# A change to a kernel

A Trainium2 kernel in raw Bass. Each change is traced through the code before it is run; then its result is given, and at the end why.

## The inputs

From the reference program:

~~~python
D_MODEL = 1024
BATCH = 1
SEQ = 512
DEPTH = 1
N_MIXERS = 4
N_SSD_LAYERS = (DEPTH + N_MIXERS - 1) // N_MIXERS
N_GLA_LAYERS = (DEPTH + N_MIXERS - 2) // N_MIXERS
N_RWKV_LAYERS = (DEPTH + N_MIXERS - 3) // N_MIXERS
N_S5_LAYERS = (DEPTH + N_MIXERS - 4) // N_MIXERS
DEEPNORM_ALPHA = (2 * DEPTH) ** 0.25
DEEPNORM_BETA = (8 * DEPTH) ** -0.25
LN_EPS = 1e-5
RMS_EPS = 1e-5
SSD_D_INNER = 2 * D_MODEL
SSD_HEAD_DIM = 64
SSD_N_HEADS = SSD_D_INNER // SSD_HEAD_DIM
SSD_N_GROUPS = 4
SSD_D_STATE = 128
SSD_CONV = 4
SSD_CHUNK = 64
SSD_CONV_DIM = SSD_D_INNER + 2 * SSD_N_GROUPS * SSD_D_STATE
SSD_IN_DIM = SSD_D_INNER + SSD_CONV_DIM + SSD_N_HEADS
GLA_N_HEADS = 4
GLA_D_K = D_MODEL // 2
GLA_D_V = D_MODEL
GLA_GATE_RANK = 16
GLA_TAU = 16.0
GLA_CHUNK = 64
GLA_IN_DIM = 2 * GLA_D_K + 2 * GLA_D_V + GLA_GATE_RANK
RWKV_HEAD_DIM = 64
RWKV_N_HEADS = D_MODEL // RWKV_HEAD_DIM
RWKV_DECAY_LORA = 64
RWKV_A_LORA = 64
RWKV_GATE_LORA = 160
RWKV_GN_EPS = 64e-5
TOP_K = 2
~~~

## The kernel

This version passes the check below. Parts that the changes do not touch are left out, as marked.

~~~python
from contextlib import ExitStack
import numpy as np
import concourse.bass as bass
from concourse import mybir
F32 = mybir.dt.float32
F32R = mybir.dt.float32r
I32 = mybir.dt.int32
ALU = mybir.AluOpType
ACT = mybir.ActivationFunctionType
AX = mybir.AxisListType
ds = bass.ds
P = 128
D = 1024
T = 512
DC = D // P
TT = T // P
G = 4
HG = 8
HD = 64
NS = 128
DI = 2048
GW = DI // G
NTAP = 4
XBC = 2
NT = XBC + GW // P
ZT = GW // P
COL_X, COL_B, COL_C, COL_DT = DI, 2 * DI, 2 * DI + G * NS, 2 * DI + 2 * G * NS
E = 16
EG = 4
ROUNDS = T // P
ALPHA = 2.0 ** 0.25
EPS = 1e-5
MU = DC + DC // 2
CONSTS = 17
RING = 4
AHEAD = 8
DUMP = T
BLOCKS = ROUNDS * E
def build(nc, x, c, ada_w, ada_b, ln1_g, ln1_b, ln2_g, ln2_b, w_in, conv_w, conv_b, dt_bias, a_log,
          d_skip, norm_g, w_out, w_up, w_down, router_w, router_b, out):
    ctx = ExitStack()
    with ctx:
        def space(stack, name, words, dtype):
            whole = stack.enter_context(nc.sbuf_tensor(name, [P, words], dtype))
            top = [0]
            def place(n, at=None):
                if at is None:
                    at = top[0]
                    top[0] += n
                assert at + n <= words, (name, at + n)
                return whole[:, at:at + n]
            place.top = top
            return place
        def sem(name):
            return ctx.enter_context(nc.semaphore(name))
        place = space(ctx, "both", 10126 + 1 + TT, F32)
        ident = place(P)
        ones = place(P)
        causal = place(P)
        before = place(P)
        iota = place(P)
        taps = place(120).rearrange("p (k j) -> p k j", k=5)
        normg = place(16)
        dskip = place(16)
        ccol = place(DC)
        cact = place(DC)
        modc = place(16)
        onep = place(4)
        gmask = place(4)
        every8 = place(HG)
        earlier, later = (place(16).rearrange("p (e j) -> p e j", e=4) for _ in range(2))
        epsc = place(1)
        dtb = place(1)
        aneg = place(1)
        tok = place(TT * 96).rearrange("p (c s h) -> p c s h", c=TT, s=3)
        elast = place(HG * G * TT).rearrange("p (j n) -> p j n", j=HG)
        oacc = place(TT * D).rearrange("p (t n) -> p t n", t=TT)
        st6 = place(12 * TT).rearrange("p (t s n) -> p t s n", t=TT, s=2)
        mv = place(2 * TT).rearrange("p (t n) -> p t n", t=TT)
# ... lines 80 to 85 left out
        both = place
        nblk_i = ctx.enter_context(nc.sbuf_tensor("nblk_i", [1, 2], I32))
        h2d = nc.dram_tensor("h2d", (T + P, D), F32).ap()
        ysum = nc.dram_tensor("ysum", (T + P, D), F32).ap()
        half = ExitStack()
        place = space(half, "early", 8 * D, F32)
# ... lines 92 to 94 left out
        place = space(half, "ssd_r", 2 * DC * T + 4 * D + 2 * 4 * T + G * T + HG, F32R)
# ... lines 96 to 100 left out
        place = space(half, "ssd", 23724, F32)
# ... lines 102 to 128 left out
        acc = place(D)
        ada = place(2 * D).rearrange("p (s n) -> p s n", s=2)
        hraw = ada.rearrange("p s (h t) -> p (s h) t", h=2)
        squares = [ebc[:, 0, :], ebc[:, 1, :]] + [mh[:, i].rearrange("p c t -> p (c t)") for i in range(2)]
        accA = place(2 * D, state_at)
# ... lines 134 to 140 left out
        place = space(half, "moe", 20480, F32)
# ... lines 142 to 164 left out
        def r4(w, n=E):
            m0[0] += w * n
            return both(w * n, m0[0] - w * n)
# ... lines 168 to 172 left out
        place = space(half, "moe_r", 21200, F32R)
# ... lines 174 to 178 left out
        whi = place(TT * E).rearrange("p (t e) -> p t e", t=TT)
        place = space(half, "moe_i", BLOCKS + 1 + 2, I32)
        idx = place(BLOCKS + 1)
        gix = place(1)
        six = place(1)
        half.close()
        ps = ctx.enter_context(nc.psum_tensor("ps", [P, 8, 512], F32))
        bank = lambda i: ps[:, i, :]
        bank4 = lambda i: ps[:, i, :].rearrange("p (c t) -> p c t", c=4)
        def sems(names):
            return [sem(n) for n in names.split()]
        ld_c, ld_small, ld_x, ld_wdt, ld_b0, ld_bg, ld_x2, ld_ln, ld_r, ld_out = sems("ld_c ld_small ld_x ld_wdt ld_b0 ld_bg ld_x2 ld_ln ld_r ld_out")
        s_const, s_cact, s_acc0, s_adaA, s_modp, s_modc, s_rowp, s_rowc = sems("s_const s_cact s_acc0 s_adaA s_modp s_modc s_rowp s_rowc")
        s_xtp, s_hraw, s_hinh, s_hinl, s_hinv = sems("s_xtp s_hraw s_hinh s_hinl s_hinv")
        s_dth, s_dtl, s_dtp, s_dtv, s_pre, s_prea = sems("s_dth s_dtl s_dtp s_dtv s_pre s_prea")
        s_tokp, s_tok, s_elp, s_el = sems("s_tokp s_tok s_elp s_el")
        s_uh, s_ul, s_unit = sems("s_uh s_ul s_unit")
        s_cv0, s_tap, s_cv, s_silu, s_gtap, s_zc, s_zs = sems("s_cv0 s_tap s_cv s_silu s_gtap s_zc s_zs")
        s_cb, s_cbm, s_btr, s_btok, s_xtr, s_xdt, s_xw, s_gc = sems("s_cb s_cbm s_btr s_btok s_xtr s_xdt s_xw s_gc")
        s_st, s_stu, s_stm = sems("s_st s_stu s_stm")
        s_abc, s_seg, s_dec, s_e, s_m, s_ch = sems("s_abc s_seg s_dec s_e s_m s_ch")
        s_y, s_y1, s_yz, s_sq, s_sqs, s_ms = sems("s_y s_y1 s_yz s_sq s_sqs s_ms")
        s_var, s_sqrt, s_rs, s_yh, s_yl = sems("s_var s_sqrt s_rs s_yh s_yl")
        s_out, s_oacc, s_adau, s_bc, s_bcu, s_accz = sems("s_out s_oacc s_adau s_bc s_bcu s_accz")
        s_n, s_fold, s_var1, s_sd1, s_shift, s_nrm, s_om, s_gain, s_done = sems("s_n s_fold s_var1 s_sd1 s_shift s_nrm s_om s_gain s_done")
        s_h2m, s_h2f, s_x1p, s_zero = sems("s_h2m s_h2f s_x1p s_zero")
        s_h2t, s_h2tc, s_lg, s_mx, s_ex, s_mask, s_pos, s_nblk = sems("s_h2t s_h2tc s_lg s_mx s_ex s_mask s_pos s_nblk")
        s_wh, s_wl, s_wu = sems("s_wh s_wl s_wu")
        s_tab, s_tabc, s_sel, s_idxp, s_idx, s_gix, s_six, s_ready = sems("s_tab s_tabc s_sel s_idxp s_idx s_gix s_six s_ready")
        ld_zero, ld_h2, ld_g, ld_sc = sems("ld_zero ld_h2 ld_g ld_sc")
        s_xgt, s_xeh, s_xel, s_gate, s_hid, s_hp, s_hTh, s_hTl, s_ye = sems("s_xgt s_xeh s_xel s_gate s_hid s_hp s_hTh s_hTl s_ye")
        ld_adaA = [sem(f"ld_adaA{i}") for i in range(DC)]
        ld_ada = [sem(f"ld_ada{i}") for i in range(2)]
        ld_u = [sem(f"ld_u{i}") for i in range(2)]
        ld_y = [sem(f"ld_y{i}") for i in range(TT)]
        ld_w = [sem(f"ld_w{i}") for i in range(RING)]
        rows_bank = lambda t: 4 - 2 * (t % 2)
        x_banks = (0, 6, 7, 1)
        ctx.enter_context(nc.allow_non_contiguous_dma("columns of a few constants"))
        block = ctx.enter_context(nc.Block())
        def groups(run, body, last):
            with run.Fori(0, G - 1) as g:
                body(g)
            last(G - 1)
        ZU, XU, OU = ZT, NT, 4
        TU = ZU + XU + OU
        assert XU % 2 == 0 and TU % 2 == 0 and ZU % 2 == 0
        def unit_z(g, i):
            return TU * g + (XU + i)
        def unit_x(g, i):
            return i if isinstance(g, int) and g == 0 else TU * g + (i - TU + XU + ZU)
        def unit_o(g, q, last):
            return TU * g + (XU + ZU + (0 if last else XU) + q)
        def moe_unit(b, i, first=False):
            return AHEAD + i if first else MU * b + (AHEAD + i - 4)
        def moe_loads(b, i, first=False):
            return 16 * (i // RING + 1) if first else 16 * (MU // RING) * b + 16 * (i // RING)
        @block.sync
        def _(sp):
            sp.dma_start(ccol, c.rearrange("a (p k) -> p (a k)", k=DC)).then_inc(ld_c, 16)
            adaA_v = ada_w.rearrange("l (p k) n -> p (l k) n", k=DC)
            for k in range(DC):
                sp.dma_start(adaA[k], adaA_v[:, k, 0:2 * D]).then_inc(ld_adaA[k], 16)
                if k == 0:
                    sp.wait_ge(s_acc0, 1)
                    sp.dma_start(accA[0:1, :], ada_b[0:1, 0:2 * D]).then_inc(ld_b0, 16)
            for t in range(TT):
                sp.dma_start(oacc[:, t, :], x[0, t * P:(t + 1) * P, :]).then_inc(ld_x, 16)
            w_v = w_in.rearrange("l (k p) n -> p (l k) n", p=P)
            def load_tile(u, slot, col):
                if not (isinstance(u, int) and u < 2):
                    sp.wait_ge(s_ul, u - 1)
                sp.dma_start(stage[:, slot, :].rearrange("p (k n) -> p k n", k=DC), w_v[:, :, ds(col, P)]).then_inc(ld_u[slot], 16)
            def load_x(g, i):
                load_tile(unit_x(g, i), i % 2, g * NS + (COL_B, COL_C)[i] if i < XBC else g * GW + (COL_X + (i - XBC) * P))
            for i in range(NT):
                load_x(0, i)
            wo_v = w_out.rearrange("l (g k p) n -> p (l g) k n", p=P, k=4)
            def ada_piece(g, k):
                sp.wait_ge(s_adau, DC * g + max(k, 1))
                sp.dma_start(ada[:, k % 2, :], adaA_v[:, k, ds(g * D + 2 * D, D)]).then_inc(ld_ada[k % 2], 16)
            def turn(g, last):
                load_z = lambda i: load_tile(unit_z(g, i), i % 2, g * GW + i * P)
                load_z(0)
                load_z(1)
                sp.wait_ge(s_accz, g + 1)
                sp.dma_start(acc[0:1, :], ada_b[0:1, ds(g * D + 2 * D, D)]).then_inc(ld_bg, 16)
                ada_piece(g, 0)
                ada_piece(g, 1)
# ... lines 268 to 271 left out
                def load_o(q):
                    sp.wait_ge(s_ul, unit_o(g, q, last) - 1)
                    sp.dma_start(stage[:, q % 2, :].rearrange("p (k n) -> p k n", k=4),
                                 wo_v[:, ds(g, 1), :, q * 256:(q + 1) * 256].rearrange("p a k n -> p (a k) n")).then_inc(ld_u[q % 2], 16)
# ... lines 276 to 301 left out
            def load_up(e, i):
                sp.dma_start(ring[:, i % RING, :], up_v[ds(e, 1), :, i, :].rearrange("a p n -> p (a n)")).then_inc(ld_w[i % RING], 16)
            def load_down(e, j):
                sp.dma_start(ring[:, j % RING, :].rearrange("p (k n) -> p k n", k=2),
                             dn_v[ds(e, 1), :, 2 * j:2 * j + 2, :].rearrange("a p k n -> p (a k) n")).then_inc(ld_w[j % RING], 16)
            for i in range(RING - 1):
                load_up(0, i)
            for t in range(TT):
                sp.wait_ge(s_h2f, t + 1)
                sp.dma_start(h2d[t * P:(t + 1) * P, :], oacc[:, t, :]).then_inc(ld_h2, 16)
            sp.wait_ge(s_lg, TT)
            load_up(0, RING - 1)
# ... lines 314 to 345 left out
        def _(pool):
            pool.memset(ones, 1.0).then_inc(s_const, 1)
            pool.memset(epsc, EPS).then_inc(s_const, 1)
            pool.memset(onep, 1.0).then_inc(s_const, 1)
            pool.iota(iota, pattern=[[1, P]], base=0, channel_multiplier=0, allow_small_or_imprecise_dtypes=True).then_inc(s_const, 1)
            pool.iota(dumpc, pattern=[[0, 1]], base=DUMP, channel_multiplier=1, allow_small_or_imprecise_dtypes=True).then_inc(s_const, 1)
            pool.iota(tokc, pattern=[[P, TT]], base=-DUMP, channel_multiplier=1, allow_small_or_imprecise_dtypes=True).then_inc(s_const, 1)
            pool.wait_ge(s_const, 6)
            pool.memset(onep[:, 1:2], 0.0).then_inc(s_const, 1)
            sel_of = lambda out, op, base, pattern, cm: pool.affine_select(out=out, in_=ones[:, 0:out.free_size()], compare_op=op, fill=0.0, base=base, pattern=pattern, channel_multiplier=cm)
            sel_of(causal, ALU.is_ge, 0, [[1, P]], -1).then_inc(s_const, 1)
            sel_of(before, ALU.is_ge, -1, [[1, P]], -1).then_inc(s_const, 1)
            sel_of(ident, ALU.is_equal, 0, [[1, P]], -1).then_inc(s_const, 1)
            sel_of(gmask, ALU.is_ge, 0, [[-HG, G]], 1).then_inc(s_const, 1)
            sel_of(earlier, ALU.is_ge, -1, [[1, 4], [-1, 4]], 0).then_inc(s_const, 1)
            sel_of(later, ALU.is_ge, -1, [[-1, 4], [1, 4]], 0).then_inc(s_const, 1)
            pool.wait_ge(s_const, 11)
            pool.affine_select(out=gmask, in_=gmask, compare_op=ALU.is_ge, fill=0.0, base=HG - 1,
                               pattern=[[HG, G]], channel_multiplier=-1).then_inc(s_const, 1)
            pool.memset(halves[0:2, :], 1.0).then_inc(s_const, 1)
            pool.wait_ge(s_const, 15)
            pool.affine_select(out=halves[0:2, :], in_=halves[0:2, :], compare_op=ALU.is_ge, fill=0.0, base=0,
                               pattern=[[1, P]], channel_multiplier=-HD).then_inc(s_const, 1)
            pool.wait_ge(s_const, 16)
            pool.affine_select(out=halves[0:2, :], in_=halves[0:2, :], compare_op=ALU.is_ge, fill=0.0, base=HD - 1,
                               pattern=[[-1, P]], channel_multiplier=HD).then_inc(s_const, 1)
            def unit_low(u, slot):
                pool.wait_ge(s_uh, u + 1)
                pool.tensor_tensor(wsplit[:, slot, 1, :], stage[:, slot, :], wsplit[:, slot, 0, :].bitcast(F32), ALU.subtract).then_inc(s_ul, 1)
            pool.wait_ge(s_dth, 1)
            pool.tensor_tensor(dtsplit[1], wdt, dtsplit[0].bitcast(F32), ALU.subtract).then_inc(s_dtl, 1)
            for k in range(0, DC, 2):
                pool.wait_ge(s_hinh, k + 1)
                pool.tensor_tensor(hin[:, 1, k, :], hraw[:, k % 4, :], hin[:, 0, k, :].bitcast(F32), ALU.subtract).then_inc(s_hinl, 1)
            unit_low(0, 0)
            unit_low(1, 1)
            pool.wait_ge(s_xtp, DC)
            pool.memset(oacc, 0.0).then_inc(s_zero, 1)
            pool.memset(acc, 0.0).then_inc(s_accz, 1)
            pool.wait_ge(s_zero, 1)
            pool.dma_start(ysum[T:T + P, :], oacc[:, 1, :]).then_inc(ld_sc, 16)
            for i in range(2, XU):
                unit_low(i, i % 2)
            def decayed_c(g, h):
                pool.wait_ge(s_e, HG * g + h + 2)
                if h >= 4:
                    pool.wait_ge(s_y, 4 * g + (h - 4) // 2 + 1)
                pool.tensor_tensor(ch[:, h % 4, :], cT[:, P:], ebc[:, h % 2, P:], ALU.mult).then_inc(s_ch, 1)
            def turn(g, last):
                heads_after = {1: (0, 1), 2: (2,), 3: (3,), 4: (4, 5), 5: (6, 7)}
                for i in range(TU - (XU if last else 0)):
                    unit_low(TU * g + (XU + i), i % 2)
                    for h in heads_after.get(i, ()):
                        decayed_c(g, h)
                    if i == (5 if last else 7):
# ... lines 401 to 407 left out
            def fold_rows():
                pool.wait_ge(ld_ln, 16 * 2)
                pool.wait_ge(s_bcu, 2 * 3 + 1)
                pool.tensor_tensor(rowtmp, lnr[:, 1, :], modr[:, 2, :], ALU.mult).then_inc(s_fold, 1)
                pool.wait_ge(s_fold, 1)
                pool.tensor_tensor(modr[:, 1, :], rowtmp, modr[:, 1, :], ALU.add).then_inc(s_fold, 1)
                pool.tensor_tensor(modr[:, 2, :], lnr[:, 0, :], modr[:, 2, :], ALU.mult).then_inc(s_fold, 1)
# ... lines 415 to 423 left out
            def gather(n):
                pool.wait_ge(s_idx, n + 1)
                if not (isinstance(n, int) and n == 0):
                    pool.wait_ge(s_xgt, 2 * n)
                pool.tensor_copy(gix, idx[:, ds(n, 1)]).then_inc(s_gix, 1)
                pool.wait_ge(s_gix, n + 1)
                pool.sem_inc(s_ready, 1)
                pool.indirect_dma_start(xg, None, h2d, bass.IndirectOffsetOnAxis(ap=gix, axis=0),
                                        bounds_check=T + P - 1, oob_is_err=False).then_inc(ld_g, 16)
            def select(n):
                pool.wait_ge(s_idxp, n)
                pool.tensor_copy(tabc, tab[:, :, ds(n, 1), :].rearrange("p t a c -> p t (a c)")).then_inc(s_tabc, 1)
                pool.wait_ge(s_tabc, n + 1)
                pool.sem_inc(s_ready, 1)
                for t in range(TT):
                    op = pool.tensor_scalar(sel[:, t, :], iota, tabc[:, t, 3:4].bitcast(F32), None, ALU.is_equal)
                op.then_inc(s_sel, 1)
            def widen(n, count):
                cols = (slice(None), slice(None), ds(n * (D // E), D // E))
                row = lambda a: lnr[:, a:a + 1, ds(n * (D // E), D // E)].broadcast_to([P, TT, D // E])
                pool.tensor_tensor(x1[cols], xt[cols], row(0), ALU.mult).then_inc(s_x1p, 1)
                pool.wait_ge(s_x1p, 2 * count + 1)
                pool.tensor_tensor(x1[cols], x1[cols], row(1), ALU.add).then_inc(s_x1p, 1)
            def scatter(n, rows):
                pool.wait_ge(ld_sc, 16 * n + 16)
                pool.tensor_copy(six, idx[:, ds(n, 1)]).then_inc(s_six, 1)
                pool.wait_ge(s_ye, n + 2)
                pool.wait_ge(s_six, n + 1)
                pool.sem_inc(s_ready, 1)
                pool.indirect_dma_start(ysum, bass.IndirectOffsetOnAxis(ap=six, axis=0), rows, None,
                                        bounds_check=T + P - 1, oob_is_err=True, compute_op=ALU.add).then_inc(ld_sc, 16)
# ... lines 455 to 470 left out
            def gated(t):
                pool.wait_ge(ld_y[t], 16)
                pool.tensor_tensor(ytok[:, t, :], ytok[:, t, :], modr[:, 3, :], ALU.mult).then_inc(s_om, 1)
            def gain(t):
                pool.wait_ge(s_nrm, TT + t + 1)
                pool.tensor_tensor(xt[:, t, :], xt[:, t, :], lnr2[:, 0, :], ALU.mult).then_inc(s_gain, 1)
# ... lines 477 to 485 left out
        def _(act):
# ... lines 487 to 494 left out
            act.wait_ge(ld_c, 16)
            act.activation(cact, ccol, ACT.Silu).then_inc(s_cact, 1)
            def unit_high(u, slot, nth):
                act.wait_ge(ld_u[slot], 16 * nth)
                if not (isinstance(u, int) and u < 2):
                    act.wait_ge(s_unit, u - 1)
                act.activation(wsplit[:, slot, 0, :], stage[:, slot, :], ACT.Identity).then_inc(s_uh, 1)
# ... lines 502 to 505 left out
            for k in range(DC):
                act.wait_ge(s_hraw, k + 1)
                act.activation(hin[:, 0, k, :], hraw[:, k % 4, :], ACT.Identity).then_inc(s_hinh, 1)
            unit_high(0, 0, 1)
            unit_high(1, 1, 1)
# ... lines 511 to 516 left out
            def turn_unit(g, i):
                unit_high(TU * g + (XU + i), i % 2, TU // 2 * g + (XU // 2 + i // 2 + 1))
            def conv0(g, i):
                act.wait_ge(s_unit, unit_x(g, i) + 1)
                if i == 0:
                    act.wait_ge(s_gtap, 3 * g + 3)
                if i >= 2 or not (isinstance(g, int) and g == 0):
                    act.wait_ge(s_silu, NT * g + i - 1)
                act.activation(conv[:, i % 2, :], bank(i % 2), ACT.Identity, bias=gtaps[:, 4, i:i + 1],
                               scale=gtaps[:, 3, i:i + 1]).then_inc(s_cv0, 1)
            def silu(g, i):
                act.wait_ge(s_cv, NT * g + i + 1)
                to = bT if i == 0 else cT if i == 1 else xT[:, i - XBC, :]
                act.activation(to, conv[:, i % 2, :], ACT.Silu).then_inc(s_silu, 1)
            def zcopy(g, i):
                act.wait_ge(s_unit, unit_z(g, i) + 1)
                act.activation(yT[:, i, :], bank(i % 2), ACT.Identity).then_inc(s_zc, 1)
            def exps(g, h):
                act.wait_ge(s_seg, HG * g + h + 1)
                act.activation(seg[:, h % 2], seg[:, h % 2], ACT.Exp).then_inc(s_dec, 1)
                if h >= 2:
                    act.wait_ge(s_ch, HG * g + h - 1)
                act.activation(ebc[:, h % 2, :], bank(2 + h % 2), ACT.Exp).then_inc(s_e, 1)
            def square(g, q):
                act.wait_ge(s_yz, 4 * g + q + 1)
                if q == 0:
                    act.wait_ge(s_ch, HG * g + HG)
                act.activation(squares[q], yT[:, q, :], ACT.Square).then_inc(s_sq, 1)
# ... lines 545 to 621 left out
            act.wait_ge(s_zero, 1)
            act.dma_start(h2d[T:T + P, :], oacc[:, 0, :]).then_inc(ld_zero, 16)
            for t in range(TT):
                act.dma_start(ysum[t * P:(t + 1) * P, :], oacc[:, 1, :]).then_inc(ld_zero, 16)
            groups(act, lambda g: turn(g, False), lambda g: turn(g, True))
            def router_rows(t):
                for j in range(2):
                    act.wait_ge(s_h2t, 2 * t + j + 1)
                    if t >= 2:
                        act.wait_ge(s_lg, t - 1)
                    act.activation(h2T[t % 2][:, 4 * j:4 * j + 4, :], bank4(rows_bank(t) + j), ACT.Identity).then_inc(s_h2tc, 1)
            def normalise(t, n):
                act.wait_ge(s_var1, n + 1)
                act.activation(rstd[:, t:t + 1], mv[:, t, 1:2], ACT.Sqrt, bias=epsc).then_inc(s_sd1, 1)
                act.wait_ge(s_shift, n + 1)
                act.activation(xt[:, t, :], xt[:, t, :], ACT.Identity, bias=shift[:, t:t + 1], scale=rstd[:, t:t + 1]).then_inc(s_nrm, 1)
            def high(b, i, first=False):
                u = moe_unit(b, i, first)
                act.wait_ge(ld_w[i % RING], moe_loads(b, i, first))
                if not (first and i < RING):
                    act.wait_ge(s_wu, u - RING + 1)
                act.activation(wr[:, i % RING, 0, :], ring[:, i % RING, :], ACT.Identity).then_inc(s_wh, 1)
# ... lines 644 to 654 left out
            def rows_high(n, j):
                act.wait_ge(s_xgt, 2 * n + j + 1)
                act.activation(xe[:, 0, 4 * j:4 * j + 4, :], bank4(4 + j), ACT.Identity).then_inc(s_xeh, 1)
            def hidden_high(n, j, to):
                act.wait_ge(s_hp, 2 * n + j + 3)
                act.activation(to[:, 0, 4 * j:4 * j + 4, :], bank4(4 + j), ACT.Identity).then_inc(s_hTh, 1)
            def gates(b, u):
                act.wait_ge(s_wu, u)
                for j in range(2):
                    act.activation(sgate[:, j * 512:(j + 1) * 512], bank(j), ACT.Silu).then_inc(s_gate, 1)
            def evacuate(n, u, to, first_bank):
                act.wait_ge(s_wu, u)
                act.activation(to.rearrange("p (n f) -> p n f", n=2), ps[:, first_bank:first_bank + 2, :], ACT.Identity,
                               scale=wslot[:, ds(n, 1)]).then_inc(s_ye, 1)
# ... lines 669 to 702 left out
            final = act.value_load(nblk_i[0:1, 1:2], min_val=E - 1, max_val=BLOCKS - 1)
            with act.Fori(1, final) as b:
                moe(b, False, False)
            moe(final, False, True)
            high(final + 1, 3)
            evacuate(final, moe_unit(final + 1, RING), ylast, 0)
            for t in range(TT):
                normalise(t, TT + t)
        @block.vector
        def _(dve):
            for s in (s_oacc, s_var, s_stu, s_adau, s_yl, s_bcu):
                dve.sem_inc(s, 1)
            dve.memset(accA, 0.0).then_inc(s_acc0, 1)
            dve.memset(acg.bitcast(F32), 0.0)
            dve.wait_ge(s_cact, 1)
            dve.wait_ge(ld_b0, 16)
            for k in range(DC):
                dve.wait_ge(ld_adaA[k], 16)
                if k:
                    dve.wait_ge(s_adaA, k)
                dve.scalar_tensor_tensor(accA, adaA[k], cact[:, k:k + 1], accA, ALU.mult, ALU.add).then_inc(s_adaA, 1)
            dve.wait_ge(s_rowp, 3)
            dve.tensor_copy(taps, ps[:, 0, 0:120].rearrange("p (k j) -> p k j", k=5)).then_inc(s_rowc, 1)
            dve.tensor_copy(normg, ps[:, 0, 128:144]).then_inc(s_rowc, 1)
            dve.tensor_copy(dskip, ps[:, 0, 192:208]).then_inc(s_rowc, 1)
            dve.wait_ge(s_modp, 1)
            dve.tensor_copy(modc[:, 0:DC], ps[:, 0, 160:160 + DC]).then_inc(s_modc, 1)
            dve.tensor_scalar(modc[:, DC:], ps[:, 0, 160 + DC:160 + 2 * DC], 1.0, None, ALU.add).then_inc(s_modc, 1)
            dve.wait_ge(s_modc, 2)
            def hin_low(k):
                dve.wait_ge(s_hinh, k + 1)
                dve.tensor_tensor(hin[:, 1, k, :], hraw[:, k % 4, :], hin[:, 0, k, :].bitcast(F32), ALU.subtract).then_inc(s_hinv, 1)
            for k in range(DC):
                dve.wait_ge(s_xtp, k + 1)
                if k >= 4:
                    dve.wait_ge(s_hinv if k % 2 else s_hinl, k // 2 - 1)
                dve.tensor_scalar(hraw[:, k % 4, :], bank(1 + k % 7), modc[:, DC + k:DC + k + 1], modc[:, k:k + 1],
                                  ALU.mult, ALU.add).then_inc(s_hraw, 1)
                if k >= 2 and k % 2 == 0:
                    hin_low(k - 1)
            hin_low(DC - 1)
            def xbc_taps(g):
                dve.tensor_copy(gtaps[:, :, 0:1], taps[:, :, ds(g + 16, 1)]).then_inc(s_gtap, 1)
                dve.tensor_copy(gtaps[:, :, 1:2], taps[:, :, ds(g + 20, 1)]).then_inc(s_gtap, 1)
                dve.tensor_copy(gtaps[:, :, 2:NT], taps[:, :, ds(4 * g, 4)]).then_inc(s_gtap, 1)
                dve.wait_ge(s_gtap, 3 * g + 3)
            def xbc_tile(g, i):
                dve.wait_ge(s_cv0, NT * g + i + 1)
                for n, k in enumerate((2, 1, 0)):
                    s = NTAP - 1 - k
                    if n:
                        dve.wait_ge(s_tap, 2 * (NT * g + i) + n)
                    op = dve.scalar_tensor_tensor(conv[:, i % 2, s:], ps[:, i % 2, 0:T - s], gtaps[:, k, i:i + 1],
                                                  conv[:, i % 2, s:], ALU.mult, ALU.add)
                    op.then_inc(s_cv if n == 2 else s_tap, 1)
            def seg_head(g, h):
                dve.wait_ge(s_abc, HG * g + h + 1)
                if h >= 2:
                    dve.wait_ge(s_m, HG * g + h - 1)
                for k in range(TT):
                    a = gtok[:, k, 0, h:h + 1]
                    op = dve.tensor_scalar(seg[:, h % 2, k, :], ps[:, 2 + h % 2, k * P:(k + 1) * P], a, a, ALU.min, ALU.subtract)
                op.then_inc(s_seg, 1)
            def mix_head(g, h):
                dve.wait_ge(s_dec, HG * g + h + 1)
                if h == 0:
                    dve.wait_ge(s_cbm, g + 1)
                if h >= 4:
                    dve.wait_ge(s_y, 4 * g + (h - 4) // 2 + 1)
                dve.tensor_tensor(mh[:, h % 4], seg[:, h % 2], cbm, ALU.mult).then_inc(s_m, 1)
            def ada_piece(g, k):
                dve.wait_ge(ld_ada[k % 2], 16 * (4 * g + k // 2 + 1))
                if k == 0:
                    dve.wait_ge(ld_bg, 16 * (g + 1))
                else:
                    dve.wait_ge(s_adau, DC * g + k + 1)
                dve.scalar_tensor_tensor(acc, ada[:, k % 2, :], cact[:, k:k + 1], acc, ALU.mult, ALU.add).then_inc(s_adau, 1)
            def state_step(g, k):
                dve.wait_ge(s_st, 3 * g + k + 1)
                if k == 0:
                    dve.tensor_copy(state[:, 0, :], bank(5)).then_inc(s_stu, 1)
                else:
                    dve.wait_ge(s_stu, 3 * g + k + 1)
                    el = gel[:, :, k].unsqueeze(2).broadcast_to([P, HG, HD])
                    dve.tensor_tensor(stmp.rearrange("p (h n) -> p h n", h=HG), state[:, k - 1, :].rearrange("p (h n) -> p h n", h=HG), el, ALU.mult).then_inc(s_stm, 1)
                    dve.wait_ge(s_stm, 2 * g + k)
                    dve.tensor_tensor(state[:, k, :], stmp, bank(5), ALU.add).then_inc(s_stu, 1)
            steps = [0]
            def link(op):
                steps[0] += 1
                op.then_inc(s_n, 1)
                dve.wait_ge(s_n, steps[0])
            def residual(q):
                if q == 0:
                    dve.wait_ge(ld_x2, 16 * TT)
                dve.wait_ge(s_oacc, 8 * (G - 1) + 2 * q + 3)
                cols = slice(q * 256, (q + 1) * 256)
                if q < 3:
                    link(dve.tensor_tensor(oacc[:, :, cols], oacc[:, :, cols], modr[:, 0, cols].unsqueeze(1).broadcast_to([P, TT, 256]), ALU.mult))
                    link(dve.scalar_tensor_tensor(xt[:, :, cols], xt[:, :, cols], ALPHA, oacc[:, :, cols], ALU.mult, ALU.add))
                for t in {1: (0, 1), 2: (2, 3)}.get(q, ()):
                    dve.bn_stats(st6[:, t, 0, :], xt[:, t, 0:512])
            def gate(g, q):
                dve.wait_ge(s_y, 4 * g + q + 1)
                if q >= 2:
                    dve.wait_ge(s_yz, 4 * g + q - 1)
                yt = seg[:, q % 2].rearrange("p c t -> p (c t)")
                dve.scalar_tensor_tensor(yt, xT[:, q, :], gnd[:, 1, q:q + 1], bank(6 + q % 2), ALU.mult, ALU.add).then_inc(s_y1, 1)
                dve.wait_ge(s_y1, 4 * g + q + 1)
                dve.tensor_tensor(yT[:, q, :], yt, yT[:, q, :], ALU.mult).then_inc(s_yz, 1)
            def turn(g, last):
# ... lines 814 to 843 left out
                for n in range(2):
                    dve.wait_ge(s_bc, 2 * g + n + 1)
                    dve.tensor_scalar(modr[:, ds(g, 1), n * 512:(n + 1) * 512].rearrange("p a n -> p (a n)"), bank(2 + n),
                                      onep[:, ds(g, 1)], None, ALU.add).then_inc(s_bcu, 1)
                if not last:
                    dve.memset(acc, 0.0).then_inc(s_accz, 1)
                    xbc_tile(g + 1, 1)
                gate(g, 2)
# ... lines 852 to 870 left out
                for q in range(OU):
# ... lines 872 to 880 left out
                    if last:
                        residual(q)
            dve.wait_ge(s_rowc, 3)
            xbc_taps(0)
            dve.wait_ge(s_const, CONSTS)
            dve.wait_ge(s_prea, 2)
            dve.tensor_scalar(aneg[0:32, :], aneg[0:32, :], -1.0, None, ALU.mult).then_inc(s_dtv, 1)
            v, ev, uv, cv, lv = (a[0:32] for a in dtv)
            pre = [0]
            def step(op):
                pre[0] += 1
                op.then_inc(s_pre, 1)
                dve.wait_ge(s_pre, pre[0])
# ... lines 894 to 904 left out
            dve.wait_ge(s_dtv, 1)
            dve.tensor_scalar(cv, v, aneg[0:32, :], None, ALU.mult).then_inc(s_dtv, 1)
            dve.wait_ge(s_dtv, 2)
            dve.tensor_copy(stk[32:64], v)
# ... lines 909 to 915 left out
            for g in range(G):
                dve.tensor_scalar(acg[0:32, g, :], stk[0:32], gmask[0:32, g:g + 1], None, ALU.mult).then_inc(s_dtv, 1)
            dve.wait_ge(s_dtv, 2 + G)
            for g in range(G):
                dve.scalar_tensor_tensor(acg[32:64, g, :], stk[0:32], gmask[0:32, g:g + 1], acg[0:32, g, :].bitcast(F32), ALU.mult, ALU.subtract).then_inc(s_dtv, 1)
            dve.tensor_reduce(every8, ident.rearrange("p (a j) -> p j a", j=HG), AX.X, ALU.add).then_inc(s_dtv, 1)
            dve.wait_ge(s_dtv, 3 + 2 * G)
            dve.tensor_copy(every8r, every8).then_inc(s_dtv, 1)
# ... lines 924 to 934 left out
            def scale(t, n):
                dve.wait_ge(s_var1, n + 1)
                dve.wait_ge(s_sd1, n + 1)
                link(dve.reciprocal(rstd[:, t:t + 1], rstd[:, t:t + 1]))
                dve.scalar_tensor_tensor(shift[:, t:t + 1], mv[:, t, 0:1], -1.0, rstd[:, t:t + 1], ALU.mult, ALU.mult).then_inc(s_shift, 1)
            def last_quarter(t):
                cols = slice(3 * 256, D)
                link(dve.tensor_tensor(oacc[:, t, cols], oacc[:, t, cols], modr[:, 0, cols], ALU.mult))
                link(dve.scalar_tensor_tensor(xt[:, t, cols], xt[:, t, cols], ALPHA, oacc[:, t, cols], ALU.mult, ALU.add))
                link(dve.bn_stats(st6[:, t, 1, :], xt[:, t, 512:]))
                dve.bn_aggr(mv[:, t, :], st6[:, t].rearrange("p s n -> p (s n)")).then_inc(s_var1, 1)
            def modulate(t):
                if t == 1:
                    dve.wait_ge(s_h2m, 1)
                else:
                    dve.wait_ge(s_nrm, t + 1)
                    link(dve.tensor_tensor(h2f[t], xt[:, t, :], modr[:, 2, :], ALU.mult))
                dve.tensor_tensor(h2f[t], h2f[t], modr[:, 1, :], ALU.add).then_inc(s_h2f, 1)
# ... lines 953 to 965 left out
            def low(b, i, first=False):
                dve.wait_ge(s_wh, moe_unit(b, i, first) + 1)
                dve.tensor_tensor(wr[:, i % RING, 1, :], ring[:, i % RING, :], wr[:, i % RING, 0, :].bitcast(F32), ALU.subtract).then_inc(s_wl, 1)
# ... lines 969 to 982 left out
            def ranks(val, rank):
                this = val.unsqueeze(3).broadcast_to([P, val.shape[1], 4, 4])
                other = val.unsqueeze(2).broadcast_to([P, val.shape[1], 4, 4])
                ge, gt = (c[:, 0:val.shape[1]] for c in pairs)
                of = lambda m: m.unsqueeze(1).broadcast_to([P, val.shape[1], 4, 4])
                dve.tensor_tensor(ge, other, this, ALU.is_ge)
                link(dve.tensor_tensor(gt, other, this, ALU.is_gt))
                dve.tensor_tensor(ge, ge, of(earlier), ALU.mult)
                link(dve.tensor_tensor(gt, gt, of(later), ALU.mult))
                link(dve.tensor_tensor(ge, ge, gt, ALU.add))
                link(dve.tensor_reduce(rank, ge, AX.X, ALU.add))
# ... lines 994 to 1026 left out
            def slots(n):
                dve.wait_ge(s_idxp, n + 1)
                dve.tensor_scalar(idx[:, ds(n, 1)], ps[:, 4, 0:1], dumpc, None, ALU.add)
                dve.tensor_scalar(wslot[:, ds(n, 1)], ps[:, 4, 1:2], ps[:, 4, 2:3], None, ALU.add).then_inc(s_idx, 1)
            link(dve.tensor_reduce(nbf[:, 0:1], ps[:, 7, TT * E:TT * E + E], AX.X, ALU.max))
            slots(0)
# ... lines 1033 to 1036 left out
            dve.tensor_scalar(nblk_i[0:1, 0:1], nbf[0:1, 1:2], float(E), None, ALU.add)
            dve.tensor_scalar(nblk_i[0:1, 1:2], nbf[0:1, 1:2], float(E - 1), None, ALU.add).then_inc(s_nblk, 1)
            low(0, 1, True)
            slots(1)
            low(0, 2, True)
            def rows_low(n, j):
                dve.wait_ge(s_xeh, 2 * n + j + 1)
                h = slice(4 * j, 4 * j + 4)
                dve.tensor_tensor(xe[:, 1, h, :], bank4(4 + j), xe[:, 0, h, :].bitcast(F32), ALU.subtract).then_inc(s_xel, 1)
            def hidden(b, j):
                half = slice(j * 512, (j + 1) * 512)
                dve.wait_ge(s_gate, 2 * b + j + 1)
                dve.tensor_tensor(hid[:, half], sgate[:, half], bank(2 + j), ALU.mult).then_inc(s_hid, 1)
            def hidden_low(n, j, to):
                dve.wait_ge(s_hTh, 2 * n + j + 3)
                h = slice(4 * j, 4 * j + 4)
                dve.tensor_tensor(to[:, 1, h, :], bank4(4 + j), to[:, 0, h, :].bitcast(F32), ALU.subtract).then_inc(s_hTl, 1)
# ... lines 1054 to 1096 left out
            def gated(t):
                dve.wait_ge(ld_y[t], 16)
                link(dve.tensor_tensor(ytok[:, t, :], ytok[:, t, :], modr[:, 3, :], ALU.mult))
            def sums(t):
                if t % 2:
                    dve.wait_ge(s_om, t // 2 + 1)
                link(dve.scalar_tensor_tensor(xt[:, t, :], x1[:, t, :], ALPHA, ytok[:, t, :], ALU.mult, ALU.add))
                dve.bn_stats(st6[:, t, 0, :], xt[:, t, 0:512])
                link(dve.bn_stats(st6[:, t, 1, :], xt[:, t, 512:]))
                dve.bn_aggr(mv[:, t, :], st6[:, t].rearrange("p s n -> p (s n)")).then_inc(s_var1, 1)
            def finish(t):
                if t < 3:
                    dve.wait_ge(s_gain, t + 2)
                else:
                    dve.wait_ge(s_nrm, TT + t + 1)
                    link(dve.tensor_tensor(xt[:, t, :], xt[:, t, :], lnr2[:, 0, :], ALU.mult))
                dve.tensor_tensor(xt[:, t, :], xt[:, t, :], lnr2[:, 1, :], ALU.add).then_inc(s_done, 1)
# ... lines 1114 to 1122 left out
            sums(3)
            scale(2, TT + 2)
            scale(3, TT + 3)
            finish(1)
            finish(3)
            finish(2)
        @block.tensor
        def _(pe):
            mm = nc.tensor.matmul
            pe.wait_ge(s_const, CONSTS)
            def x_chunk(k):
                for t in range(TT):
                    op = nc.tensor.transpose(ps[:, 1 + k % 7, t * P:(t + 1) * P], oacc[:, t, k * P:(k + 1) * P], ident)
                op.then_inc(s_xtp, 1)
            pe.wait_ge(ld_small, 16 * 6)
            nc.tensor.transpose(ps[:, 0, 0:120], rows[0:120, 0, :], ident[0:120, 0:120]).then_inc(s_rowp, 1)
            nc.tensor.transpose(ps[:, 0, 128:144], rows[0:16, 1, :], ident[0:16, 0:16]).then_inc(s_rowp, 1)
            mm(ps[:, 0, 192:208], halves[0:2, :], dsrow[0:2, :], start=True, stop=True).then_inc(s_rowp, 1)
            pe.wait_ge(s_rowc, 3)
            pe.wait_ge(s_adaA, DC)
            for j in range(16):
                op = mm(ps[:, 0, 160 + j:161 + j], accA[:, j * P:(j + 1) * P], ones[:, 0:1], start=True, stop=True)
            op.then_inc(s_modp, 1)
            pe.wait_ge(ld_x, 16 * TT)
            for k in range(DC):
                if k == 7:
                    pe.wait_ge(s_hraw, 1)
                x_chunk(k)
            def parts(slot, k, n):
                return wsplit[:, slot, 0, :].rearrange("p (k n) -> p k n", k=k), wsplit[:, slot, 1, :].rearrange("p (k n) -> p k n", k=k)
            def tile(u, slot, to):
                pe.wait_ge(s_ul, u + 1)
                wh, wl = parts(slot, DC, P)
                for k in range(DC):
                    mm(to, wh[:, k, :], hin[:, 0, k, :], start=(k == 0), stop=False)
                    mm(to, wh[:, k, :], hin[:, 1, k, :], start=False, stop=False)
                    op = mm(to, wl[:, k, :], hin[:, 0, k, :], start=False, stop=(k == DC - 1))
                op.then_inc(s_unit, 1)
            def xbc_tile(g, i):
                if i >= 2:
                    pe.wait_ge(s_cv, NT * g + i - 1)
                elif not isinstance(g, int):
                    pe.wait_ge(s_zc, ZT * (g - 1) + i + 3)
                tile(unit_x(g, i), i % 2, bank(i % 2))
            def z_tile(g, i):
                if i >= 2:
                    pe.wait_ge(s_zc, ZT * g + i - 1)
                elif i == 0:
                    pe.wait_ge(s_xw, 3 * g + 1)
                else:
                    pe.wait_ge(s_xdt, TT * g + 4)
                tile(unit_z(g, i), i % 2, bank(i % 2))
            pe.wait_ge(s_dtl, 1)
            pe.wait_ge(s_hraw, 3)
            for k in range(DC):
                pe.wait_ge(s_hinv if k % 2 else s_hinl, k // 2 + 1)
                mm(ps[0:32, 3, :], dtsplit[0][:, k, :], hin[:, 0, k, :], start=(k == 0), stop=False)
                mm(ps[0:32, 3, :], dtsplit[0][:, k, :], hin[:, 1, k, :], start=False, stop=False)
# ... lines 1181 to 1195 left out
            def acum_rows(g, h):
                if h < 2:
                    pe.wait_ge(s_bcu, 2 * g + 1)
                else:
                    pe.wait_ge(s_e, HG * g + h - 1 + 1)
                mm(bank(2 + h % 2), every8r[:, h:h + 1].broadcast_to([P, P]),
                   acg[:, ds(g, 1), :].rearrange("p a t -> p (a t)"), start=True, stop=True).then_inc(s_abc, 1)
            def state_sum(g, k):
                pe.wait_ge(s_xw, 3 * g + k + 1)
                if k == 0:
                    pe.wait_ge(s_btok, g + 1)
                else:
                    pe.wait_ge(s_stu, 3 * g + k + 1)
                mm(bank(5), btok[:, k, :], xw[:, k, :], start=True, stop=True).then_inc(s_st, 1)
            def y_pair(g, q):
                pe.wait_ge(s_m, HG * g + 2 * q + 2)
# ... lines 1212 to 1225 left out
            def turn(g, last):
# ... lines 1227 to 1266 left out
                for n in range(2):
                    mm(bank(2 + n), ones, acc[:, n * 512:(n + 1) * 512], start=True, stop=True).then_inc(s_bc, 1)
                if not last:
                    xbc_tile(g + 1, 1)
# ... lines 1271 to 1284 left out
                for q in range(OU):
                    pe.wait_ge(s_ul, unit_o(g, q, last) + 1)
                    wh, wl = parts(q % 2, 4, 256)
                    for j in range(2):
                        if q:
                            pe.wait_ge(s_oacc, 8 * g + 2 * q + j)
                        for t in (2 * j, 2 * j + 1):
                            to, tt = ps[:, 6 + j, (t % 2) * 256:(t % 2 + 1) * 256], slice(t * P, (t + 1) * P)
                            for k in range(4):
                                mm(to, ysplit[:, 0, k, tt], wh[:, k, :], start=(k == 0), stop=False)
                                mm(to, ysplit[:, 0, k, tt], wl[:, k, :], start=False, stop=False)
                                op = mm(to, ysplit[:, 1, k, tt], wh[:, k, :], start=False, stop=(k == 3))
                        op.then_inc(s_unit if j else s_out, 1)
            pe.wait_ge(s_tok, 1)
            pe.wait_ge(s_el, 1)
            groups(pe, lambda g: turn(g, False), lambda g: turn(g, True))
            def rows_turned(t):
                pe.wait_ge(s_h2f, t + 1)
                for j in range(2):
                    if t >= 2:
                        pe.wait_ge(s_h2tc, 2 * t - 3 + j)
                    for k in range(4):
                        op = nc.tensor.transpose(ps[:, rows_bank(t) + j, k * P:(k + 1) * P], h2f[t][:, (4 * j + k) * P:(4 * j + k + 1) * P], ident)
                    op.then_inc(s_h2t, 1)
            def logits(t):
                if t == 0:
                    pe.wait_ge(ld_r, 32)
                pe.wait_ge(s_h2tc, 2 * t + 2)
                for k in range(DC):
                    op = mm(ps[:, 6, t * E:(t + 1) * E], h2T[t % 2][:, k, :], rw[:, k, :], start=(k == 0), stop=(k == DC - 1))
                op.then_inc(s_lg, 1)
# ... lines 1316 to 1321 left out
            mm(ps[:, 7, 0:(TT + 1) * E], ones, cum.rearrange("p t e -> p (t e)"), start=True, stop=False)
            mm(ps[:, 7, 0:TT * E], before, mask.rearrange("p t e -> p (t e)"), start=False, stop=True).then_inc(s_pos, 1)
            def slot_rows(n):
                pe.wait_ge(s_sel, n + 1)
                for t in range(TT):
                    op = mm(ps[:, 4, 0:4], sel[:, t, :], tabc[:, t, :], start=(t == 0), stop=(t == TT - 1))
                op.then_inc(s_idxp, 1)
            def turn_rows(n):
                pe.wait_ge(ld_g, 16 * n + 16)
                pe.wait_ge(s_idx, n + 2)
                for j in range(2):
                    for k in range(4):
                        d = 4 * j + k
                        op = nc.tensor.transpose(ps[:, 4 + j, k * P:(k + 1) * P], xg[:, d * P:(d + 1) * P], ident)
                    op.then_inc(s_xgt, 1)
            def turn_hidden(n):
                for j in range(2):
                    pe.wait_ge(s_hid, 2 * n + j + 3)
                    for k in range(4):
                        d = 4 * j + k
                        op = nc.tensor.transpose(ps[:, 4 + j, k * P:(k + 1) * P], hid[:, d * P:(d + 1) * P], ident)
                    op.then_inc(s_hp, 1)
            def products(to, xh, xl, wh, wl, start, stop):
                n = range(len(to))
                for i in n:
                    mm(to[i], xh, wh[i], start=start, stop=False)
                for i in n:
                    mm(to[i], xh, wl[i], start=False, stop=False)
                for i in n:
                    op = mm(to[i], xl, wh[i], start=False, stop=stop)
                return op
            def down(u, j, first_bank, rows):
                slot = j % RING
                pe.wait_ge(s_wl, u + 1)
                for kk in range(2):
                    k = 2 * j + kk
                    cols = [[wr[:, slot, s, kk * D + n * 512:kk * D + (n + 1) * 512] for n in range(2)] for s in range(2)]
                    op = products([bank(first_bank), bank(first_bank + 1)], rows[:, 0, k, :], rows[:, 1, k, :], cols[0], cols[1], k == 0, k == DC - 1)
                op.then_inc(s_wu, 1)
            def moe(b, first, last):
                for i in range(DC):
# ... lines 1363 to 1367 left out
                    cols = [[wr[:, i % RING, s, n * 512:(n + 1) * 512] for n in range(4)] for s in range(2)]
                    products([bank(n) for n in range(4)], xe[:, 0, i, :], xe[:, 1, i, :], cols[0], cols[1], i == 0, i == DC - 1).then_inc(s_wu, 1)
                    if i == 1 and not first:
                        pe.wait_ge(s_xel, 2 * b + 2)
# ... lines 1372 to 1402 left out
NAMES = ["x", "c", "ada_w", "ada_b", "ln1_g", "ln1_b", "ln2_g", "ln2_b", "ssd_w_in", "ssd_conv_w", "ssd_conv_b",
         "ssd_dt_bias", "ssd_a_log", "ssd_d", "ssd_norm_g", "ssd_w_out", "moe_w_up", "moe_w_down", "router_w", "router_b"]
def kernel(**inputs):
# ... lines 1406 to 1409 left out
    for name in NAMES:
        a = np.ascontiguousarray(inputs[name])
        arrays[f"in_{name}"] = a
        args.append(nc.dram_tensor(f"in_{name}", a.shape, mybir.dt.from_np(a.dtype), kind="ExternalInput").ap())
    args.append(nc.dram_tensor("out_y", (1, T, D), F32, kind="ExternalOutput").ap())
# ... lines 1415 to 1418 left out
~~~

## The check

Each version is built for the chip and then run in the instruction-level simulator with its race detector on. The run must end, and the outputs must be finite and agree with the reference within bounds. A version can fail by a data race, a semaphore race, a deadlock, NaN or inf, wrong values, a read of memory that it has not written, or a refusal by the build. The simulator fills memory that was never written with NaN and refuses most reads of bytes that still belong to an earlier tile.

## Change 1, to the kernel above

~~~diff
--- before.py
+++ after.py
@@ -53,7 +53,7 @@
             return place
         def sem(name):
             return ctx.enter_context(nc.semaphore(name))
-        place = space(ctx, "both", 10126 + 1 + TT, F32)
+        place = space(ctx, "both", 10110 + 1 + TT, F32)
         ident = place(P)
         ones = place(P)
         causal = place(P)
@@ -64,7 +64,6 @@
         dskip = place(16)
         ccol = place(DC)
         cact = place(DC)
-        modc = place(16)
         onep = place(4)
         gmask = place(4)
         every8 = place(HG)
@@ -188,7 +187,7 @@
         def sems(names):
             return [sem(n) for n in names.split()]
         ld_c, ld_small, ld_x, ld_wdt, ld_b0, ld_bg, ld_x2, ld_ln, ld_r, ld_out = sems("ld_c ld_small ld_x ld_wdt ld_b0 ld_bg ld_x2 ld_ln ld_r ld_out")
-        s_const, s_cact, s_acc0, s_adaA, s_modp, s_modc, s_rowp, s_rowc = sems("s_const s_cact s_acc0 s_adaA s_modp s_modc s_rowp s_rowc")
+        s_const, s_cact, s_acc0, s_adaA, s_modp, s_accw, s_rowp, s_rowc = sems("s_const s_cact s_acc0 s_adaA s_modp s_accw s_rowp s_rowc")
         s_xtp, s_hraw, s_hinh, s_hinl, s_hinv = sems("s_xtp s_hraw s_hinh s_hinl s_hinv")
         s_dth, s_dtl, s_dtp, s_dtv, s_pre, s_prea = sems("s_dth s_dtl s_dtp s_dtv s_pre s_prea")
         s_tokp, s_tok, s_elp, s_el = sems("s_tokp s_tok s_elp s_el")
@@ -212,6 +211,8 @@
         ld_u = [sem(f"ld_u{i}") for i in range(2)]
         ld_y = [sem(f"ld_y{i}") for i in range(TT)]
         ld_w = [sem(f"ld_w{i}") for i in range(RING)]
+        x_bank = lambda k: 1 + k % 6
+        mod_bank = lambda k: 0 if k < 4 else 7
         rows_bank = lambda t: 4 - 2 * (t % 2)
         x_banks = (0, 6, 7, 1)
         ctx.enter_context(nc.allow_non_contiguous_dma("columns of a few constants"))
@@ -242,8 +243,9 @@
                 if k == 0:
                     sp.wait_ge(s_acc0, 1)
                     sp.dma_start(accA[0:1, :], ada_b[0:1, 0:2 * D]).then_inc(ld_b0, 16)
-            for t in range(TT):
-                sp.dma_start(oacc[:, t, :], x[0, t * P:(t + 1) * P, :]).then_inc(ld_x, 16)
+                if k == DC - 3:
+                    for t in range(TT):
+                        sp.dma_start(oacc[:, t, :], x[0, t * P:(t + 1) * P, :]).then_inc(ld_x, 16)
             w_v = w_in.rearrange("l (k p) n -> p (l k) n", p=P)
             def load_tile(u, slot, col):
                 if not (isinstance(u, int) and u < 2):
@@ -379,13 +381,12 @@
                 pool.tensor_tensor(hin[:, 1, k, :], hraw[:, k % 4, :], hin[:, 0, k, :].bitcast(F32), ALU.subtract).then_inc(s_hinl, 1)
             unit_low(0, 0)
             unit_low(1, 1)
+            for i in range(2, XU):
+                unit_low(i, i % 2)
             pool.wait_ge(s_xtp, DC)
             pool.memset(oacc, 0.0).then_inc(s_zero, 1)
-            pool.memset(acc, 0.0).then_inc(s_accz, 1)
             pool.wait_ge(s_zero, 1)
             pool.dma_start(ysum[T:T + P, :], oacc[:, 1, :]).then_inc(ld_sc, 16)
-            for i in range(2, XU):
-                unit_low(i, i % 2)
             def decayed_c(g, h):
                 pool.wait_ge(s_e, HG * g + h + 2)
                 if h >= 4:
@@ -712,7 +713,10 @@
         def _(dve):
             for s in (s_oacc, s_var, s_stu, s_adau, s_yl, s_bcu):
                 dve.sem_inc(s, 1)
-            dve.memset(accA, 0.0).then_inc(s_acc0, 1)
+            dve.memset(accA, 0.0).then_inc(s_accw, 1)
+            dve.wait_ge(s_accw, 1)
+            dve.memset(accA[32:33, D:2 * D], 1.0).then_inc(s_acc0, 1)
+            dve.memset(acc, 0.0).then_inc(s_accz, 1)
             dve.memset(acg.bitcast(F32), 0.0)
             dve.wait_ge(s_cact, 1)
             dve.wait_ge(ld_b0, 16)
@@ -725,18 +729,16 @@
             dve.tensor_copy(taps, ps[:, 0, 0:120].rearrange("p (k j) -> p k j", k=5)).then_inc(s_rowc, 1)
             dve.tensor_copy(normg, ps[:, 0, 128:144]).then_inc(s_rowc, 1)
             dve.tensor_copy(dskip, ps[:, 0, 192:208]).then_inc(s_rowc, 1)
-            dve.wait_ge(s_modp, 1)
-            dve.tensor_copy(modc[:, 0:DC], ps[:, 0, 160:160 + DC]).then_inc(s_modc, 1)
-            dve.tensor_scalar(modc[:, DC:], ps[:, 0, 160 + DC:160 + 2 * DC], 1.0, None, ALU.add).then_inc(s_modc, 1)
-            dve.wait_ge(s_modc, 2)
+            modcol = lambda j: ps[:, mod_bank(j % DC), 160 + j:161 + j]
             def hin_low(k):
                 dve.wait_ge(s_hinh, k + 1)
                 dve.tensor_tensor(hin[:, 1, k, :], hraw[:, k % 4, :], hin[:, 0, k, :].bitcast(F32), ALU.subtract).then_inc(s_hinv, 1)
             for k in range(DC):
+                dve.wait_ge(s_modp, k // 4 + 1)
                 dve.wait_ge(s_xtp, k + 1)
                 if k >= 4:
                     dve.wait_ge(s_hinv if k % 2 else s_hinl, k // 2 - 1)
-                dve.tensor_scalar(hraw[:, k % 4, :], bank(1 + k % 7), modc[:, DC + k:DC + k + 1], modc[:, k:k + 1],
+                dve.tensor_scalar(hraw[:, k % 4, :], bank(x_bank(k)), modcol(DC + k), modcol(k),
                                   ALU.mult, ALU.add).then_inc(s_hraw, 1)
                 if k >= 2 and k % 2 == 0:
                     hin_low(k - 1)
@@ -1132,21 +1134,24 @@
             pe.wait_ge(s_const, CONSTS)
             def x_chunk(k):
                 for t in range(TT):
-                    op = nc.tensor.transpose(ps[:, 1 + k % 7, t * P:(t + 1) * P], oacc[:, t, k * P:(k + 1) * P], ident)
+                    op = nc.tensor.transpose(ps[:, x_bank(k), t * P:(t + 1) * P], oacc[:, t, k * P:(k + 1) * P], ident)
                 op.then_inc(s_xtp, 1)
             pe.wait_ge(ld_small, 16 * 6)
             nc.tensor.transpose(ps[:, 0, 0:120], rows[0:120, 0, :], ident[0:120, 0:120]).then_inc(s_rowp, 1)
             nc.tensor.transpose(ps[:, 0, 128:144], rows[0:16, 1, :], ident[0:16, 0:16]).then_inc(s_rowp, 1)
             mm(ps[:, 0, 192:208], halves[0:2, :], dsrow[0:2, :], start=True, stop=True).then_inc(s_rowp, 1)
             pe.wait_ge(s_rowc, 3)
+            pe.wait_ge(ld_x, 16 * TT)
+            for k in range(6):
+                x_chunk(k)
             pe.wait_ge(s_adaA, DC)
-            for j in range(16):
-                op = mm(ps[:, 0, 160 + j:161 + j], accA[:, j * P:(j + 1) * P], ones[:, 0:1], start=True, stop=True)
-            op.then_inc(s_modp, 1)
-            pe.wait_ge(ld_x, 16 * TT)
             for k in range(DC):
-                if k == 7:
-                    pe.wait_ge(s_hraw, 1)
+                for j in (DC + k, k):
+                    op = mm(ps[:, mod_bank(k), 160 + j:161 + j], accA[:, j * P:(j + 1) * P], ones[:, 0:1], start=True, stop=True)
+                if k % 4 == 3:
+                    op.then_inc(s_modp, 1)
+            for k in (6, 7):
+                pe.wait_ge(s_hraw, k - 5)
                 x_chunk(k)
             def parts(slot, k, n):
                 return wsplit[:, slot, 0, :].rearrange("p (k n) -> p k n", k=k), wsplit[:, slot, 1, :].rearrange("p (k n) -> p k n", k=k)
~~~

### Trace

1. Hunks in order.
- `both` shrinks from 10126 to 10110 words, and `modc` (16 words) is removed.
- `s_modc` is replaced by `s_accw`.
- New `x_bank(k) = 1 + k % 6` and `mod_bank(k)`, which is 0 for k < 4, else 7.
- SP: the `x` loads into `oacc` (`ld_x`) move inside the `adaA` loop, at k = 5.
- Pool: `unit_low(2..5)` moves ahead of the `oacc` memset; the `acc` memset (`s_accz`) leaves Pool.
- DVE: the `accA` memset signals `s_accw`; partition 32, columns 1024..2047, is set to 1.0 (`s_acc0`); the `acc` memset moves here.
- DVE: the `modc` copies and their waits go; `hraw` takes both scalars from PSUM through `modcol`, after `s_modp >= k//4+1`.
- PE: chunks 0..5 are transposed before the modulation matmuls, which are split over banks 0 and 7; chunks 6 and 7 follow.

2. Space. 10126 − 16 = 10110 matches the removed `place(16)`, so the placements fit as before.

3. SP. The `oacc` loads had no wait of their own and have none now. PE still waits `ld_x >= 64` before `x_chunk(0)`, the full count of four DMAs.

4. `accA` seeding. The 1.0 memset follows `dve.wait_ge(s_accw, 1)`. The bias DMA into partition 0 waits `s_acc0 >= 1`, now raised by the second memset, which ran after the first finished. DVE waits `ld_b0 >= 16` before the first accumulate, so both memsets precede it through SP. Partition 32 starts a quadrant. The matmul against `ones[:, 0:1]` sums all 128 partitions, so columns 1024..2047 (j = 8..15) gain exactly 1, the same as the removed `ALU.add` of 1.0 on `modc[:, DC:]`.

5. Modulation matmuls. k = 0 writes bank 0 columns 168 and 160; k = 3 writes 171 and 163, then `s_modp` = 1; k = 4 writes bank 7 columns 172 and 164; k = 7 writes 175 and 167, then `s_modp` = 2. `modcol(DC+k)` uses `mod_bank((8+k) % 8) = mod_bank(k)`, so readers match writers. Does `start=True` erase earlier columns? The Trainium skill, "PSUM — Partial Sum Buffer", says it clears only the written-bits of the bank and leaves the data readable; each group here is one matmul, so nothing accumulates. DVE's copies from bank 0 are done by `pe.wait_ge(s_rowc, 3)`. While DVE reads bank 0 for k = 0..3, PE writes bank 7, then banks 1, 2 and 3: disjoint from bank 0.

6. Operand legality. The `tensor_scalar` has one PSUM tensor input and two fp32 PSUM pointer scalars. The same PSUM page allows one PSUM tensor input and does not count pointer scalars; both scalars share a dtype. Legal.

7. Chunk banks. k = 0..5 use banks 1..6, k = 6 bank 1, k = 7 bank 2. Chunk 6 waits `s_hraw >= 1` (bank 1 read), chunk 7 waits `s_hraw >= 2` (bank 2 read). `s_hraw` 1 and 2 need only `s_modp >= 1` and `s_xtp` 1, 2, which PE raises earlier, so no cycle forms. Bank 0's transposes and `x_chunk` touch no common bank.

8. Later writers of these banks. The dt matmul writes bank 3 after `s_hraw >= 3`; bank 3 holds chunk 2, read by the third `hraw`. Its loop ends with k = 7 waiting `s_hinv >= 4`, raised by `hin_low(7)`, which waits `s_hinh >= 8`, which ACT raises after `s_hraw >= 8`. So every PE instruction after that loop follows all reads of banks 0, 7, 1 and 2, including the new scalar reads that the removed `s_modc` wait used to finish early. `xbc_tile(0, 0)` into bank 0 is called after that point in the listing (lines 1181 to 1195 are left out); `tile` reads all of `hin`, so it needs those waits ahead of it.

9. The `acc` memset. Is `acc` aliased at kernel start? It is `place(D)` from the running top of `ssd`, whereas `accA` is placed at `state_at`, an earlier name's address, and `hraw` lies on `ada`, placed after `acc`. `adaA` is defined in left-out lines, so whether it covers `acc` cannot be read. If it did, the `adaA[k]` DMAs for k = 0 have no wait and would meet this memset. The printed lines show no such alias. The SP write `acc[0:1]` waits `s_accz >= 1`, now raised by DVE; DVE's `ada_piece(0, 0)` waits `ld_bg >= 16`. `s_accz` = 1 has one source, and the later increments come in turns after `s_bc`, which depend on the DMA that waited for 1. The neighbours on DVE write `accA` and `acg`, other bytes.

10. Pool reorder: deadlock? `unit_low(i)` waits `s_uh >= i+1`. ACT's `unit_high(u)` waits `s_unit >= u-1`, and PE's `tile` waits `s_ul`. Does any of these need `s_zero` before unit 5? ACT's `wait_ge(s_zero, 1)` stands immediately before `groups(act, ...)`; the group-0 prologue that calls `unit_high(2..5)` is in left-out lines before it, since `turn_unit` starts at `XU + i` = 6. SP's `load_x(0, 0..5)` waits only on `s_ul`. `s_accz` no longer comes from Pool, and SP needed it only in `turn`, after `load_z(0)` and `load_z(1)` (units 6, 7, waiting `s_ul >= 5` and 6), which Pool supplies before its memset. No printed wait closes a cycle.

11. The later `oacc` memset. It still follows `s_xtp >= 8`, so all transposes have read `oacc`. Readers of the zeros wait `s_zero >= 1` (Pool's and ACT's DMAs). DVE's accumulation into `oacc` in group 0 is left out (lines 872 to 880), but it depends on the out matmuls, which wait `s_ul >= unit_o(0, 0) + 1 = 17`. Pool raises `s_ul` 7 and above only in `turn`, after its own `wait_ge(s_zero, 1)`, so the memset is complete. Do ACT's zero-copying DMAs finish reading `oacc` before it is overwritten? That needs a wait on `ld_zero` and `ld_sc` in left-out lines; the race detector goes by ordering, and the change alters neither semaphore nor count. ACT now stalls on `s_zero` until after `unit_low(5)`; Pool reaches the memset without needing ACT's turn, so the stall ends.

12. Did the old Pool position give an order now lost? `unit_low(2..5)` previously followed the `s_xtp` and `s_zero` waits. They touch `stage` and `wsplit`, guarded by `s_uh`, and `unit_low(2)` follows PE's unit 0, hence all transposes. The `acc` memset formerly followed `s_xtp >= 8`, hence `s_adaA >= 8`; that order is the one lost, and it matters only under the alias of step 9.

13. Weighing. No printed line shows a certain fault. The riskiest printed access is DVE's scalar read of banks 0 and 7 while PE keeps writing; it is closed by `dve.wait_ge(s_modp, k // 4 + 1)` on the write side and `pe.wait_ge(s_hinv ..., k // 2 + 1)` at k = 7 on the reuse side. The residual risks are a race from the early `acc` memset against an unseen `adaA` placement, then a cycle through unseen prologue lines. The forecast is a pass.

Verdict before the run: it passes the check (chance of passing: 66 in 100).

### Result

The version passed the check. It also gave the right result on a Trainium2 chip.

## Why change 1 passed

A near version failed with a data race:

~~~text
PsumBankConflict: PSUM bank conflict (core 0): DVE READ(ps) and the earlier PE WRITE(ps) both use PSUM bank 0, partitions 0-31, and nothing orders them: the earlier instruction is PE instruction #37 and engine DVE is only synchronized with PE instructions through #33.
Prior Instruction I-3052 :  PE Matmult out=[dt.float32@ps_set+162:[[4096, 128], [1, 1]]] in=[dt.float32@both_set+128:[[10115, 128], [1, 1]], dt.float32@ssd_set+18688:[[23724, 128], [1, 128]]] start_tensor_calc=True stop_tensor_calc=True tile_size=(128, 128) tile_position=(0, 0)  update:S[s_modp]++1
[cut]
~~~

From that version to this one:

~~~diff
--- before.py
+++ after.py
@@ -212,4 +212,6 @@
         ld_y = [sem(f"ld_y{i}") for i in range(TT)]
         ld_w = [sem(f"ld_w{i}") for i in range(RING)]
+        x_bank = lambda k: 1 + k % 6
+        mod_bank = lambda k: 0 if k < 4 else 7
         rows_bank = lambda t: 4 - 2 * (t % 2)
         x_banks = (0, 6, 7, 1)
@@ -728,14 +730,14 @@
             dve.tensor_copy(normg, ps[:, 0, 128:144]).then_inc(s_rowc, 1)
             dve.tensor_copy(dskip, ps[:, 0, 192:208]).then_inc(s_rowc, 1)
-            modcol = lambda j: ps[:, 0, 160 + j:161 + j]
+            modcol = lambda j: ps[:, mod_bank(j % DC), 160 + j:161 + j]
             def hin_low(k):
                 dve.wait_ge(s_hinh, k + 1)
                 dve.tensor_tensor(hin[:, 1, k, :], hraw[:, k % 4, :], hin[:, 0, k, :].bitcast(F32), ALU.subtract).then_inc(s_hinv, 1)
             for k in range(DC):
-                dve.wait_ge(s_modp, k + 1)
+                dve.wait_ge(s_modp, k // 4 + 1)
                 dve.wait_ge(s_xtp, k + 1)
                 if k >= 4:
                     dve.wait_ge(s_hinv if k % 2 else s_hinl, k // 2 - 1)
-                dve.tensor_scalar(hraw[:, k % 4, :], bank(1 + k % 7), modcol(DC + k), modcol(k),
+                dve.tensor_scalar(hraw[:, k % 4, :], bank(x_bank(k)), modcol(DC + k), modcol(k),
                                   ALU.mult, ALU.add).then_inc(s_hraw, 1)
                 if k >= 2 and k % 2 == 0:
@@ -1133,5 +1135,5 @@
             def x_chunk(k):
                 for t in range(TT):
-                    op = nc.tensor.transpose(ps[:, 1 + k % 7, t * P:(t + 1) * P], oacc[:, t, k * P:(k + 1) * P], ident)
+                    op = nc.tensor.transpose(ps[:, x_bank(k), t * P:(t + 1) * P], oacc[:, t, k * P:(k + 1) * P], ident)
                 op.then_inc(s_xtp, 1)
             pe.wait_ge(ld_small, 16 * 6)
@@ -1141,14 +1143,15 @@
             pe.wait_ge(s_rowc, 3)
             pe.wait_ge(ld_x, 16 * TT)
-            for k in range(DC - 1):
+            for k in range(6):
                 x_chunk(k)
             pe.wait_ge(s_adaA, DC)
             for k in range(DC):
                 for j in (DC + k, k):
-                    op = mm(ps[:, 0, 160 + j:161 + j], accA[:, j * P:(j + 1) * P], ones[:, 0:1], start=True, stop=True)
-                op.then_inc(s_modp, 1)
-                if k == 2:
-                    pe.wait_ge(s_hraw, 1)
-                    x_chunk(DC - 1)
+                    op = mm(ps[:, mod_bank(k), 160 + j:161 + j], accA[:, j * P:(j + 1) * P], ones[:, 0:1], start=True, stop=True)
+                if k % 4 == 3:
+                    op.then_inc(s_modp, 1)
+            for k in (6, 7):
+                pe.wait_ge(s_hraw, k - 5)
+                x_chunk(k)
             def parts(slot, k, n):
                 return wsplit[:, slot, 0, :].rearrange("p (k n) -> p k n", k=k), wsplit[:, slot, 1, :].rearrange("p (k n) -> p k n", k=k)
~~~

The weakest place is DVE reading its two scalars straight from PSUM through `modcol` while PE is still issuing modulation matmuls. The deciding rule is in the Trainium skill, "PSUM — Partial Sum Buffer": two engines on one bank and quadrant collide even at different columns, so guards go by bank.

The near version kept all 16 columns in bank 0 and released DVE per pair with `dve.wait_ge(s_modp, k + 1)`. The message names a PE write to bank 0, column 162 (the k = 2 pair, I-3052, PE #37), and a DVE read synchronized only through #33. That is the k = 0 read of columns 168 and 160: three row instructions and 28 chunk transposes make #1 to #31, the k = 0 pair ends at #33, and #34 to #37 are the pairs k = 1 and k = 2.

Here `mod_bank` puts k = 0..3 in bank 0 and k = 4..7 in bank 7. `if k % 4 == 3` raises `s_modp` on the last matmul of each bank, and `dve.wait_ge(s_modp, k // 4 + 1)` holds each read until its bank is complete. `x_bank = 1 + k % 6` frees bank 7, which chunk 6 held under `1 + k % 7`. `pe.wait_ge(s_hraw, k - 5)` guards the reuse of banks 1 and 2. The original kernel waited once, after all 16 matmuls. The near version on a chip: not run.

The trace in hindsight. Steps 5 and 7 decided it: they matched writers to readers by bank and kept PE off bank 0 during DVE's reads. Step 12 holds: `unit_low(2)` waits `s_uh >= 3`, `unit_high(2)` waits `s_unit >= 1`, and the `acc` memset did lose its `s_xtp` order. One size is misstated: step 1 gives `both` as 10126 and 10110 words, but with `+ 1 + TT` it goes from 10131 to 10115, the row length in the message; the difference of 16 in step 2 stands. Steps 8, 9, 10 and 11 rested on left-out lines (`xbc_tile(0, 0)` position, `adaA` placement, ACT's prologue, `ld_zero` waits). The pass with the race detector on settles those doubts for the simulator: no reported race on `acc`, no cycle through `s_zero`.

To carry over. When a PSUM-to-SBUF copy is dropped and an engine reads PSUM scalars directly, check that its wait covers every matmul into that bank, not just the columns it reads, and that later writers of the bank wait for the last read.
